# A change to a kernel

A Trainium2 kernel in Tile. Each change is traced through the code before it is run; then its result is given, and at the end why.

## The inputs

From the reference program:

~~~python
D_MODEL = 1024
BATCH = 1
SEQ = 1024
DEPTH = 1
CONV_DIM = D_MODEL
CONV_KERNEL = 31
SSM_EXPAND = 2
SSM_DIM = SSM_EXPAND * D_MODEL
SSM_HEAD_DIM = 64
SSM_HEADS = SSM_DIM // SSM_HEAD_DIM
SSM_GROUPS = 4
SSM_STATE = 128
SSM_CONV = 4
SSM_CHUNK = 128
SSM_BC = 2 * SSM_GROUPS * SSM_STATE
FFN_DIM = 2816
FFN_CONV = 3
DN_ALPHA = (2 * DEPTH) ** 0.25
DN_BETA = (8 * DEPTH) ** -0.25
LN_EPS = 1e-5
RMS_EPS = 1e-5
IN_SIZES = (2 * CONV_DIM, SSM_DIM, SSM_DIM + SSM_BC, SSM_HEADS, D_MODEL, D_MODEL)
IN_DIM = sum(IN_SIZES)
kernel_name = "hybrid_conformer_ssd_deepnorm"
_drawn_inputs = setup_inputs
def setup_inputs(seed: int = 0) -> dict:
    key = jax.random.key(seed)
    ks = jax.random.split(key, 32)
    f32 = jnp.float32
    nrm = lambda k, shape, s: (jax.random.normal(k, shape, f32) * s).astype(f32)
    gain = lambda k, shape: 1.0 + 0.05 * jax.random.normal(k, shape, f32)
    small = lambda k, shape: 0.02 * jax.random.normal(k, shape, f32)
    dt0 = jnp.exp(jax.random.uniform(ks[12], (DEPTH, SSM_HEADS), f32)
                  * (math.log(0.1) - math.log(0.001)) + math.log(0.001))
    return {
        "x": jax.random.normal(ks[0], (BATCH, SEQ, D_MODEL), f32),
        "ln_in_g": gain(ks[1], (D_MODEL,)),
        "ln_in_b": small(ks[2], (D_MODEL,)),
        "w_in": nrm(ks[3], (DEPTH, D_MODEL, IN_DIM), D_MODEL ** -0.5),
        "conv_dw_w": nrm(ks[4], (DEPTH, CONV_KERNEL, CONV_DIM), CONV_KERNEL ** -0.5),
        "conv_dw_b": small(ks[5], (DEPTH, CONV_DIM)),
        "conv_ln_g": gain(ks[6], (DEPTH, CONV_DIM)),
        "conv_ln_b": small(ks[7], (DEPTH, CONV_DIM)),
        "w_conv_out": nrm(ks[8], (DEPTH, CONV_DIM, D_MODEL), DN_BETA * CONV_DIM ** -0.5),
        "ssm_conv_w": nrm(ks[9], (DEPTH, SSM_CONV, SSM_DIM + SSM_BC), SSM_CONV ** -0.5),
        "ssm_conv_b": small(ks[10], (DEPTH, SSM_DIM + SSM_BC)),
        "ssm_dt_bias": dt0 + jnp.log(-jnp.expm1(-dt0)),
        "ssm_a_log": jnp.log(jax.random.uniform(ks[13], (DEPTH, SSM_HEADS), f32, 1.0, 16.0)),
        "ssm_d": gain(ks[14], (DEPTH, SSM_HEADS)),
        "ssm_norm_w": gain(ks[15], (DEPTH, SSM_DIM)),
        "w_ssm_out": nrm(ks[16], (DEPTH, SSM_DIM, D_MODEL), DN_BETA * SSM_DIM ** -0.5),
        "w_o": nrm(ks[17], (DEPTH, D_MODEL, D_MODEL), DN_BETA * D_MODEL ** -0.5),
        "ln1_g": gain(ks[18], (DEPTH, D_MODEL)),
        "ln1_b": small(ks[19], (DEPTH, D_MODEL)),
        "w_ffn_up": nrm(ks[20], (DEPTH, D_MODEL, 2 * FFN_DIM), DN_BETA * D_MODEL ** -0.5),
        "ffn_dw_w": nrm(ks[21], (DEPTH, FFN_CONV, 2 * FFN_DIM), FFN_CONV ** -0.5),
        "ffn_dw_b": small(ks[22], (DEPTH, 2 * FFN_DIM)),
        "w_ffn_down": nrm(ks[23], (DEPTH, FFN_DIM, D_MODEL), DN_BETA * FFN_DIM ** -0.5),
        "ln2_g": gain(ks[24], (DEPTH, D_MODEL)),
        "ln2_b": small(ks[25], (DEPTH, D_MODEL)),
    }
def setup_inputs(seed=0):
    import zlib
    import numpy as np
    out = dict(_drawn_inputs(seed))
    spreads = {}
    factors = {'ln_in_b': 2.68,
     'conv_dw_b': 8.0,
     'conv_ln_g': 8.0,
     'conv_ln_b': 43.425,
     'ssm_conv_b': 8.0,
     'ssm_d': 8.0,
     'ssm_norm_w': 6.706,
     'ln1_b': 2.833,
     'ffn_dw_b': 8.0,
     'ln2_b': 2.812}
    for name, (base, spread) in spreads.items():
        noise = np.random.default_rng([zlib.crc32(name.encode()), seed]).standard_normal(out[name].shape)
        drawn = base * np.exp(spread * noise) if base else spread * noise
        out[name] = __import__('jax').numpy.asarray(drawn.astype(out[name].dtype))
    for name, factor in factors.items():
        out[name] = (out[name] * factor).astype(out[name].dtype)
    return out
~~~

## The kernel

This version passes the check below. Parts that the changes do not touch are left out, as marked.

~~~python
from contextlib import ExitStack
import concourse.bass as bass
import concourse.tile as tile
from concourse import mybir
from concourse.masks import make_identity, make_lower_triangular, make_upper_triangular
from concourse._compat import with_exitstack
F32 = mybir.dt.float32
F32R = mybir.dt.float32r
AF = mybir.ActivationFunctionType
ALU = mybir.AluOpType
AX = mybir.AxisListType
PSUM = bass.MemoryType.PSUM
DRAM = bass.MemoryType.DRAM
P = 128
D = 1024
T = 1024
HALF = 512
KD = D // P
FF = 2816
NF = FF // P
KC = 31
HEADS = 32
GROUPS = 4
HP = 64
ALPHA = 2.0 ** 0.25
EPS = 1e-5
PC_DTB = 0
PC_CW = 1
PC_CB = PC_CW + 8 * KC
PC_LG = PC_CB + 8
PC_LB = PC_LG + 8
PC_SW = PC_LB + 8
PC_SB = PC_SW + 24 * 4
PC_FW = PC_SB + 24
PC_FB = PC_FW + 44 * 3
PC_SD = PC_FB + 44
PC_NW = PC_SD + 16
PC_N = PC_NW + 16
RW_ING, RW_INB, RW_1G, RW_1B, RW_2G, RW_2B = (i * D for i in range(6))
RW_AL = 6 * D
RW_N = RW_AL + HEADS
CT_A, CT_G, CT_X, CT_B, CT_C, CT_GA, CT_GB, CT_Z = 0, 8, 16, 32, 36, 40, 48, 56
CT_N = 72
# ... lines 44 to 59 left out
):
    nc = tc.nc
    V, A, G, TE, SY = nc.vector, nc.scalar, nc.gpsimd, nc.tensor, nc.sync
    def pool(name, bufs=1, **kw):
        return tc.tile_pool(name=name, bufs=bufs, reuse_waits="tile", **kw)
    const = ctx.enter_context(tc.tile_pool(name="const", bufs=1))
    big = ctx.enter_context(tc.tile_pool(name="big", bufs=2))
    wst = ctx.enter_context(tc.tile_pool(name="wst", bufs=3))
    wsp = ctx.enter_context(tc.tile_pool(name="wsp", bufs=3))
    dram = ctx.enter_context(tc.tile_pool(name="scr", bufs=1, space=DRAM))
    pacc = ctx.enter_context(tc.tile_pool(name="pacc", bufs=4, space=PSUM))
    psm = ctx.enter_context(tc.tile_pool(name="psm", bufs=4, space=PSUM))
    n_ps = [0]
    def bank(which):
        n_ps[0] += 1
        pl, tag = (pacc, "acc") if which else (psm, "sm")
        return pl.tile([P, 512], F32, tag=tag, name=f"{tag}{n_ps[0]}")
    ident = const.tile([P, P], F32, name="ident")
# ... lines 78 to 80 left out
    upper = statep.tile([P, P], F32, name="upper")
    make_upper_triangular(nc, upper, 1.0, diag=True)
    later = statep.tile([P, P], F32, name="later")
    make_lower_triangular(nc, later, 1.0, diag=False)
    ones = statep.tile([P, P], F32, name="ones")
    V.memset(ones, 1.0)
    mean_w = const.tile([P, P], F32, name="mean_w")
    V.memset(mean_w, 1.0 / D)
    eps = const.tile([P, 1], F32, name="eps")
    V.memset(eps, EPS)
    quads = const.tile([P, HEADS], F32, name="quads")
# ... lines 92 to 94 left out
    pc = const.tile([P, PC_N + 80], F32, name="pc")
    a_log = statep.tile([P, HEADS], F32, name="a_log")
    u_halo = statep.tile([P, 24, 3], F32, name="u_halo")
    G.memset(u_halo, 0.0)
    v_halo = statep.tile([P, 8, KC - 1], F32, name="v_halo")
    G.memset(v_halo, 0.0)
    states = [statep.tile([P, HALF], F32, name=f"state{g}") for g in range(GROUPS)]
    dts = [statep.tile([P, 4, HEADS], F32, name=n) for n in ("dtv", "wds")]
    edc = statep.tile([P, 2, 4, HEADS], F32, name="edc")
    acs = statep.tile([P, 4, HEADS], F32, name="acs")
    h_scr = [dram.tile([HALF, D], F32, name=f"h_scr{i}") for i in range(2)]
    h1_scr = dram.tile([T, D], F32, name="h1_scr")
    first_scr = [dram.tile([2, P, HALF], F32, name=f"first_scr{j}") for j in range(NF)]
    NK = NF // 2
    b11_scr = [dram.tile([P, HALF], F32, name=f"b11_scr{k}") for k in range(NK)]
    t1_scr = [dram.tile([P, HALF], F32, name=f"t1_scr{k}") for k in range(NK)]
    b2_scr, t32_scr = (
        [dram.tile([P, T], F32, name=f"{n}_scr{k}") for k in range(NK)] for n in ("b2", "t32")
    )
    acs_scr = [dram.tile([P, P], F32, name=f"acs_scr{i}") for i in range(2)]
    nrm_scr = [dram.tile([4, P], F32, name=f"nrm_scr{i}") for i in range(2 * GROUPS)]
    c_scr = [dram.tile([8, P, HALF], F32, name=f"c_scr{i}") for i in range(2)]
    g_scr = [dram.tile([8, P, HALF], F32, name=f"g_scr{i}") for i in range(2)]
    low_scr = {
        ct: dram.tile([P, D], F32, name=f"low_scr{ct}")
# ... lines 120 to 122 left out
    y_scr = [dram.tile([8, P, HALF], F32, name=f"y_scr{i}") for i in range(2)]
    def weights(src, name, keep=None, kept=None):
        with tc.high_priority(offset=4000):
            st = wst.tile([P, D], F32, tag="st", name=f"st_{name}")
            SY.dma_start(st, src)
            w = wsp.tile([P, 2, D], F32R, tag="w", name=f"w_{name}")
# ... lines 129 to 138 left out
    def col_weights(hh, ct):
        scr = low_scr.get(ct)
        return weights(
            wcol[ct], f"c{hh}_{ct}", None if hh else scr, scr if hh else None
        )
    def big_tile(name):
        return big.tile([P, 2, KD, HALF], F32R, tag="big", name=name)
    def mm3(ps, wa, xa, start, stop, more=False):
        TE.matmul(ps, wa(0), xa(0), start=start, stop=False, skip_group_check=more)
        TE.matmul(ps, wa(0), xa(1), start=False, stop=False, skip_group_check=more)
        TE.matmul(ps, wa(1), xa(0), start=False, stop=stop, skip_group_check=more)
    def project(ps, w, xs):
        for k in range(KD):
            mm3(
                ps,
                lambda i: w[:, i, k * P : (k + 1) * P],
                lambda i: xs[:, i, k, :],
                k == 0,
                k == KD - 1,
            )
    def split_to(dst, j, src):
        A.copy(dst[:, 0, j, :], src)
        V.tensor_tensor(
            out=dst[:, 1, j, :], in0=src, in1=dst[:, 0, j, :].bitcast(F32), op=ALU.subtract
        )
    def transpose_to(dst, src, t, k0, n):
        for q in range(0, n, 4):
            pt = bank(0)
            for i in range(4):
                TE.transpose(
                    pt[:, i * P : (i + 1) * P], src[:, (q + i) * P : (q + i + 1) * P], ident
                )
            pv = pt.rearrange("p (k t) -> p k t", k=4)
            hi = dst[:, 0, k0 + q : k0 + q + 4, t * P : (t + 1) * P]
            lo = dst[:, 1, k0 + q : k0 + q + 4, t * P : (t + 1) * P]
            A.copy(hi, pv)
            V.tensor_tensor(out=lo, in0=pv, in1=hi.bitcast(F32), op=ALU.subtract)
    def row(pl, start, n, name, tag=None, eng=SY):
        r = pl.tile([P, n], F32, tag=tag or name, name=name)
        eng.dma_start(r, prow[start : start + n].partition_broadcast(P))
        return r
    def ln_part(pl, t, st, q):
        V.bn_stats(out=st[:, q, :], in_=t[:, q * 512 : (q + 1) * 512])
    def ln_stats(pl, tiles, name, sts=None):
        n = len(tiles)
        mv = pl.tile([P, n, 2], F32, tag="ln_mv", bufs=2, name=f"mv_{name}")
        rs = pl.tile([P, n], F32, tag="ln_rs", bufs=2, name=f"rs_{name}")
        for i, t in enumerate(tiles):
            if sts:
                st = sts[i]
            else:
                st = pl.tile([P, 2, 6], F32, tag="ln_st", bufs=2, name=f"st_{name}{i}")
                for q in range(2):
                    ln_part(pl, t, st, q)
            V.bn_aggr(out=mv[:, i, :], in_=st)
        A.activation(out=rs, in_=mv[:, :, 1], func=AF.Sqrt, bias=eps)
        V.reciprocal(out=rs, in_=rs)
        return mv, rs
    def ln_apply(t, mv, rs, i, g, b):
        V.scalar_tensor_tensor(
            out=t, in0=t, scalar=mv[:, i, 0:1], in1=g, op0=ALU.subtract, op1=ALU.mult
        )
        V.scalar_tensor_tensor(
            out=t, in0=t, scalar=rs[:, i : i + 1], in1=b, op0=ALU.mult, op1=ALU.add
        )
    def warm(n):
        with tc.high_priority(offset=6000):
            pt = bank(0)
            for i in range(n):
                q = i % 4 * P
                TE.transpose(pt[:, q : q + P], ident, ident)
    def ln_in_first():
        hT = big_tile("hT0")
        with pool("lnin0", side="right") as pl:
            xts, gb = [], []
            for t in range(4):
                with tc.high_priority(offset=6000 if t < 2 else 3500):
                    xt = pl.tile([P, D], F32, tag="x", bufs=4, name=f"x0_{t}")
                    SY.dma_start(xt, x[t * P : (t + 1) * P, :])
                    xts.append(xt)
                    if t == 0:
                        for i, n in enumerate(("in_g", "in_b")):
                            gb.append(pl.tile([P, D], F32, name=n))
# ... lines 222 to 231 left out
    def ln_in_second(pl):
        hT = big_tile("hT1")
        gb = [pl.tile([P, D], F32, tag=tag, name=f"in1_{tag}") for tag in ("stats", "sq")]
        for i in range(2):
            G.dma_start(gb[i], gin[i])
        for t in range(4):
            xt = pl.tile([P, D], F32, tag=f"c{t}", name=f"x1_{t}")
# ... lines 239 to 244 left out
    def time_steps(pl, hh, ps):
        dtc = pl.tile([P, HALF], F32, tag="rstd", name=f"dtc{hh}")
# ... lines 247 to 258 left out
        work = pl.tile([P, 8 * P], F32, tag="m", name=f"sp{hh}")
# ... lines 260 to 297 left out
        by_head = pl.tile([P, P], F32, tag="cbm", name=f"sp_rows{hh}")
# ... lines 299 to 308 left out
    def column(hh, hT, ct):
        ps = bank(1)
        project(ps, col_weights(hh, ct), hT)
        return ps
    def dt_columns(hh, hT):
        with tc.high_priority(offset=4000):
            st = wst.tile([P, D], F32, tag="st", name=f"st_dt{hh}")
# ... lines 316 to 331 left out
    def first_columns(hh, hT, cts):
# ... lines 333 to 336 left out
        for q in range(2):
            ts = slice(q * 256, (q + 1) * 256)
            for n, (i, j) in enumerate(((0, 0), (1, 0), (0, 1))):
                for w, ps in zip(ws, pss):
                    for k in range(KD):
                        TE.matmul(
                            ps[:, ts],
                            w[:, i, k * P : (k + 1) * P],
                            hT[:, j, k, ts],
                            start=n == 0 and k == 0,
                            stop=n == 2 and k == KD - 1,
                        )
        return [dt_columns(hh, hT)] + pss
    def conv4(pl, hh, ps, j, o=None):
        u = pl.tile([P, HALF + 3], F32, tag="u", bufs=3, name=f"u{hh}_{j}")
        if o is None:
            o = pl.tile([P, HALF], F32, tag="xbc", bufs=4, name=f"xbc{hh}_{j}")
# ... lines 354 to 370 left out
    def glu(pl, hh, hT, i):
# ... lines 372 to 376 left out
        v = pl.tile([P, HALF + KC - 1], F32, tag="v", bufs=4, name=f"v{hh}_{i}")
        s = pl.tile([P, HALF], F32, tag="sig", name=f"sig{hh}_{i}")
# ... lines 379 to 384 left out
    def conv31(pl, hh, vs):
        accs = {}
        for i, v in vs:
            wc = PC_CW + i * KC
            c = statep.tile([P, HALF], F32, tag="c", bufs=2, name=f"c{hh}_{i}")
# ... lines 390 to 412 left out
    def z_gate(pl, hh, hT, g):
        zs = pl.tile([P, 4, HALF], F32, tag="zs", bufs=2, name=f"zs{hh}_{g}")
        for i in range(4):
            A.activation(out=zs[:, i, :], in_=column(hh, hT, CT_Z + 4 * g + i), func=AF.Silu)
        return zs
    def ssd_group(pl, hh, g, xT, BT, CT, zs):
        S = states[g]
        h8 = slice(8 * g, 8 * g + 8)
        def heads(t):
            return t.rearrange("p (h q) -> p h q", h=8)
        def per_head(t):
            return t.unsqueeze(2).to_broadcast([P, 8, HP])
        ssum = pl.tile([P, HALF], F32, tag="ssum", name=f"ssum{hh}_{g}")
        for c in range(4):
            nm = f"{hh}_{g}_{c}"
            cs = slice(c * P, (c + 1) * P)
            first = hh == 0 and c == 0
            last = hh == 1 and c == 3
            ab = pl.tile([P, 8, P], F32, tag="ab", name=f"ab{nm}")
            r = c * HEADS + 8 * g
# ... lines 433 to 443 left out
            m = pl.tile([P, 8, P], F32, tag="m", name=f"m{nm}")
# ... lines 445 to 453 left out
            if not first:
                ce = pl.tile([P, 8, P], F32, tag="ce", name=f"ce{nm}")
# ... lines 456 to 459 left out
            cbm = pl.tile([P, P], F32, tag="cbm", name=f"cbm{nm}")
            V.tensor_mul(cbm, pb[:, P : 2 * P], upper)
            xs = pl.tile([P, HALF], F32, tag="xs", name=f"xs{nm}")
# ... lines 463 to 465 left out
            if not last:
                xsd = pl.tile([P, HALF], F32, tag="xsd", name=f"xsd{nm}")
# ... lines 468 to 470 left out
                bt = pl.tile([P, P], F32, tag="bt", name=f"bt{nm}")
# ... lines 472 to 504 left out
            sq = pl.tile([P, 4, P], F32, tag="sq", name=f"sq{nm}")
# ... lines 506 to 508 left out
        def scaled():
            rstd = pl.tile([P, HALF], F32, tag="rstd", name=f"rstd{hh}_{g}")
            rows = pl.tile([P, P], F32, tag="rows", name=f"rows{hh}_{g}")
# ... lines 512 to 536 left out
        def parts(yT):
            ks = slice((g % 2) * 4, (g % 2) * 4 + 4)
            hi, lo = yT[:, 0, ks], yT[:, 1, ks]
            for n in (slice(0, 2), slice(2, 4)):
                A.copy(hi[:, n], xT[:, n])
                V.tensor_tensor(
                    out=lo[:, n], in0=xT[:, n], in1=hi[:, n].bitcast(F32), op=ALU.subtract
                )
        return scaled, parts
    def ssm_out_first(pl, hh, yT):
        for j in range(8):
            w = weights(wssm[j, 0], f"so{hh}_{j}")
            ps = bank(1)
            project(ps, w, yT)
            y = pl.tile([P, HALF], F32, tag="ya", bufs=2, name=f"ya{hh}_{j}")
            A.copy(y, ps)
            SY.dma_start(y_scr[hh][j], y)
    def gate_first(pl, hh, hT, js):
        for j in js:
            pg = bank(1)
            project(pg, col_weights(hh, CT_GA + j), hT)
            ga = pl.tile([P, HALF], F32, tag="ya", bufs=2, name=f"gt{hh}_{j}")
            A.activation(out=ga, in_=pg, func=AF.Sigmoid)
            SY.dma_start(g_scr[hh][j], ga)
    def mixers(hh, hT):
        pre = first_columns(hh, hT, (CT_B, CT_C, CT_X))
        with pool(f"mixers{hh}") as pl:
            time_steps(pl, hh, pre[0])
            scaled = parts = None
            for g in range(GROUPS):
                BT = conv4(pl, hh, column(hh, hT, CT_B + g) if g else pre[1], 16 + g)
                CT = conv4(pl, hh, column(hh, hT, CT_C + g) if g else pre[2], 20 + g)
                xT = pl.tile([P, 4, HALF], F32, tag="x4", bufs=2, name=f"x4_{hh}_{g}")
# ... lines 570 to 593 left out
    def combine(hh, hT, yT, accs):
        with pool(f"comb{hh}") as pl:
            mb, gbs = [], []
            def gate():
                j = len(gbs)
                pg = bank(1)
                project(pg, weights(wcol[CT_GB + j], f"gb{hh}_{j}"), hT)
                gb = pl.tile([P, HALF], F32, tag="gate", bufs=3, name=f"gb{hh}_{j}")
                A.activation(out=gb, in_=pg, func=AF.Sigmoid)
                gbs.append(gb)
            gate()
            for j in range(8):
                if j < 7:
                    gate()
                ya = pl.tile([P, HALF], F32, tag="yb", bufs=2, name=f"yb{hh}_{j}")
# ... lines 609 to 611 left out
                m = pl.tile([P, HALF], F32, tag=f"mb{j}", name=f"mb{hh}_{j}")
# ... lines 613 to 615 left out
            with tc.high_priority(offset=900):
                cs = []
                for i in range(8):
# ... lines 619 to 621 left out
                    if i % 2 == 0:
                        pair = pl.tile([P, 2, HALF], F32, tag=f"c{i // 2}", name=f"cc{hh}_{i}")
                    SY.dma_start(pair[:, i % 2, :], c_scr[hh][i])
                    cs.append(pair[:, i % 2, :])
                stats = pl.tile([P, 2, HALF], F32, tag="stats", name=f"stats{hh}")
                squares = pl.tile([P, 2, HALF], F32, tag="sq", name=f"csq{hh}")
# ... lines 628 to 646 left out
                sT = pl.tile([P, 2, KD, HALF], F32R, tag="sT", name=f"sT{hh}")
# ... lines 648 to 658 left out
            for j in range(8):
                ga = pl.tile([P, HALF], F32, tag="gate", bufs=3, name=f"gl{hh}_{j}")
# ... lines 661 to 667 left out
    def out_proj(pl, rs, hh, mixT):
# ... lines 669 to 672 left out
        sts = [pl.tile([P, 2, 6], F32, name=f"st_o{hh}_{t}") for t in range(4)]
        for q in range(2):
            pss = [bank(1) for _ in range(4)]
            for kp in range(4):
                w = weights(wo[q, kp], f"wo{hh}_{q}_{kp}")
                for t in range(4):
                    for k in range(2):
                        mm3(
                            pss[t],
                            lambda i: mixT[:, i, 2 * kp + k, t * P : (t + 1) * P],
                            lambda i: w[:, i, k * HALF : (k + 1) * HALF],
                            kp == 0 and k == 0,
                            kp == 3 and k == 1,
                        )
            for t in range(4):
# ... lines 688 to 695 left out
    def out_proj_pairs(pl, rs, mixT, g, b, done):
        for t in range(4):
            SY.dma_start(rs[t], h_scr[1][t * P : (t + 1) * P, :])
        for pair in range(2):
            ts = (2 * pair, 2 * pair + 1)
            pss = {(t, q): bank(1) for t in ts for q in range(2)}
            for kp in range(4):
                for q in range(2):
                    w = weights(wo[q, kp], f"wo1_{pair}_{q}_{kp}")
                    for t in ts:
                        for k in range(2):
                            mm3(
                                pss[t, q],
                                lambda i: mixT[:, i, 2 * kp + k, t * P : (t + 1) * P],
                                lambda i: w[:, i, k * HALF : (k + 1) * HALF],
                                kp == 0 and k == 0,
                                kp == 3 and k == 1,
                            )
            for t in ts:
# ... lines 715 to 723 left out
    def product(ps, w, xs, first):
        for k in range(4):
            mm3(
                ps,
                lambda i: w(i)[:, k * P : (k + 1) * P],
                lambda i: xs(i)[:, k, :],
                first and k == 0,
                k == 3,
                not first,
            )
    def split_pair(pl, src, name, n=D, bufs=None, tag="w"):
        w = pl.tile([P, 2, n], F32R, tag=tag, bufs=bufs, name=f"w_{name}")
        A.copy(w[:, 0, :], src)
        V.tensor_tensor(out=w[:, 1, :], in0=src, in1=w[:, 0, :].bitcast(F32), op=ALU.subtract)
        return w
    def ffn_blocks(tp, qp, mixT):
        g, b = row(tp, RW_1G, D, "ln1_g"), row(tp, RW_1B, D, "ln1_b")
        rows = [tp.tile([P, D], F32, tag="row", bufs=3, name=f"r{t}") for t in range(4)]
        for t in range(4):
            SY.dma_start(rows[t], h1_scr[t * P : (t + 1) * P, :])
        def by_channels(r):
            pv = []
            for q in range(2):
                pt = bank(0)
                for i in range(4):
                    c = (4 * q + i) * P
                    TE.transpose(pt[:, i * P : (i + 1) * P], r[:, c : c + P], ident)
                pv.append(pt.rearrange("p (k t) -> p k t", k=4))
            return pv
        def parts(dst, src):
            A.copy(dst(0), src)
            V.tensor_tensor(out=dst(1), in0=src, in1=dst(0).bitcast(F32), op=ALU.subtract)
        b1 = big_tile("h1b1")
        raw = tp.tile([P, KD, HALF], F32, name="h1raw")
# ... lines 758 to 763 left out
        sums = [qp.tile([P, 2, 4, HALF], F32R, name=f"h1s{i}") for i in (1, 2, 3)]
        rest = [tp.tile([P, D], F32, tag="row", bufs=3, name=f"r{4 + t}") for t in range(4)]
        b2, kept = [], []
        def block_sums(t):
# ... lines 768 to 771 left out
            t0, t1, t2 = (
                tp.tile([P, 4, P], F32, tag=f"ts{i}", bufs=n, name=f"ts{i}_{t}")
# ... lines 774 to 801 left out
    def up_first(qp, bl, j):
        w = weights(wup[2 * j], f"ue{j}")
        ps = bank(1)
        for q, block in enumerate(("b11", "b21")):
            product(ps, lambda i: w[:, i, q * HALF : (q + 1) * HALF], bl[block], q == 0)
            f = qp.tile([P, HALF], F32, tag="first", bufs=4, name=f"first{q}_{j}")
            A.copy(f, ps)
            A.dma_start(first_scr[j][q], f)
    def up_weights(upp, j):
        with tc.high_priority(offset=2000):
            r1, r2 = (
                wst.tile([P, D], F32, tag="st", name=f"r{n}{j}")
                if j % 2 or not j
                else upp.tile([P, D], F32, tag="raw", bufs=2, name=f"r{n}{j}")
# ... lines 816 to 820 left out
            s3 = upp.tile([P, HALF], F32, tag="s3", name=f"s3_{j}")
# ... lines 822 to 826 left out
            w10 = split_pair(wsp, r2, f"s10_{j}")
            w3 = split_pair(upp, s3, f"s3_{j}", HALF, 2)
        return w24, w10, w3
    def up_rest(upp, bl, j, before):
        w24, w10, w3 = up_weights(upp, j)
        ug, uv = (
            upp.tile([P, T + 32], F32, tag="u", bufs=3, name=f"f{n}{j}") for n in ("ug", "uv")
        )
        s = upp.tile([P, HALF], F32, tag="s", bufs=2, name=f"s{j}")
        SY.dma_start(s, first_scr[j][0])
        SY.dma_start(ug[:, 2 : 2 + HALF], first_scr[j][1])
        G.memset(ug[:, :2], 0.0)
        G.memset(uv[:, :2], 0.0)
        ps, pz = bank(0), bank(0)
        early, late = slice(2, 2 + HALF), slice(2 + HALF, 2 + T)
        seeded = j > 1
        if seeded:
            A.copy(ps, s)
        product(ps, lambda i: w24[:, i, :HALF], bl["t2"], not seeded)
        if not seeded:
            V.tensor_tensor(out=ps, in0=s, in1=ps, op=ALU.add)
        A.copy(s, ps)
        product(pz, lambda i: w3[:, i], bl["t3"], True)
        product(ps, lambda i: w10[:, i, :HALF], bl["t1"], False)
        A.copy(uv[:, late], ps)
        V.tensor_tensor(out=uv[:, late], in0=pz, in1=uv[:, late], op=ALU.subtract)
        product(pz, lambda i: w10[:, i, HALF:], bl["t4"], False)
        V.tensor_tensor(out=uv[:, early], in0=pz, in1=s, op=ALU.subtract)
        product(ps, lambda i: w24[:, i, HALF:], bl["b22"], False)
        A.copy(ug[:, late], ps)
        os = []
        j = j // 2 + j % 2 * NK
        for jj, u in ((j, ug), (NF + j, uv)):
            o = upp.tile([P, T], F32, tag="o", bufs=3, name=f"fo{jj}")
            wc = PC_FW + 3 * jj
            A.activation(
                out=o, in_=u[:, 2 : 2 + T], func=AF.Identity, scale=pc[:, wc + 2 : wc + 3]
            )
            for k in range(2):
                V.scalar_tensor_tensor(
                    out=o,
                    in0=u[:, k : k + T],
                    scalar=pc[:, wc + k : wc + k + 1],
                    in1=o,
                    op0=ALU.mult,
                    op1=ALU.add,
                )
            os.append(o)
        og, ov = os
        A.activation(out=og, in_=og, func=AF.Silu, bias=pc[:, PC_FB + j : PC_FB + j + 1])
        V.scalar_tensor_tensor(
            out=ov,
            in0=ov,
            scalar=pc[:, PC_FB + NF + j : PC_FB + NF + j + 1],
            in1=og,
            op0=ALU.add,
            op1=ALU.mult,
        )
        early, late = slice(0, HALF), slice(HALF, T)
        if j < NK:
            G.dma_start(b11_scr[j], ov[:, early])
            return ov
        G.dma_start(b2_scr[j - NK], ov)
        a, b, t = before, ov, og
        V.tensor_tensor(out=t[:, early], in0=a[:, late], in1=b[:, late], op=ALU.subtract)
        V.tensor_tensor(out=a[:, late], in0=a[:, early], in1=a[:, late], op=ALU.subtract)
        V.tensor_tensor(out=t[:, late], in0=t[:, early], in1=a[:, early], op=ALU.subtract)
        G.dma_start(t32_scr[j - NK], t)
        G.dma_start(t1_scr[j - NK], a[:, late])
    def down(upp, dp):
        LAST = 8
        X, Y = [bank(1) for _ in range(4)], [bank(0) for _ in range(4)]
        def flat_big(name):
            return big_tile(name).bitcast(F32).rearrange("p i k t -> p (i k t)")
        kept, rows = flat_big("c3"), flat_big("rows")
        c3 = [kept[:, k * HALF : (k + 1) * HALF] for k in range(NK)]
        c4 = [dp.tile([P, HALF], F32, name=f"c4_{k}") for k in range(NK - 1)]
        c4.append(upp.tile([P, HALF], F32, tag="s3", name="c4_last"))
        rs = [rows[:, t * D : (t + 1) * D] for t in range(8)]
        sts = [dp.tile([P, 2, 6], F32, name=f"st_f{t}") for t in range(8)]
        g, b = (dp.tile([P, D], F32, name=n) for n in ("ln2_g", "ln2_b"))
        def load_rows():
            for t in range(8):
                G.dma_start(rs[t], h1_scr[t * P : (t + 1) * P, :])
            for r, start in ((g, RW_2G), (b, RW_2B)):
                G.dma_start(r, prow[start : start + D].partition_broadcast(P))
        E, L = slice(0, HALF), slice(HALF, D)
        def add(dst, x, y):
            V.tensor_tensor(out=dst, in0=x, in1=y, op=ALU.add)
        n_steps, n_raw, n_other = 0, 0, 0
        def raw(name):
            nonlocal n_raw
            n_raw += 1
            pl, tag, bufs = ((wst, "st", 3), (upp, "raw", 2))[n_raw % 5 in (1, 3)]
            return pl.tile([P, D], F32, tag=tag, bufs=bufs, name=f"{name}_{n_raw}")
        last = []
        def load(p, k):
            nonlocal n_steps, n_other
            a11, a21, a12, a22 = (wdown[h * NK + k, :, cs] for h in range(2) for cs in (E, L))
            x = (
                b11_scr[k],
                b2_scr[k][:, E],
                t32_scr[k][:, L],
                t32_scr[k][:, E],
                t1_scr[k],
                b2_scr[k][:, E],
                b2_scr[k][:, L],
            )[p]
            with tc.high_priority(offset=4000):
                st = raw("dr")
                w_st = st[:, E]
                SY.dma_start(st[:, L], x)
                w_of = (a11, a12, a22, None, a21, a22, None)[p]
                if w_of is not None:
                    SY.dma_start(w_st, w_of)
                o_of = (a21, a22, None, None, a22, t32_scr[k][:, L], None)[p]
                if o_of is not None:
                    n_other += 1
                    pl, tag = ((dp, "other"), (upp, "s"))[n_other % 2]
                    other = pl.tile([P, HALF], F32, tag=tag, bufs=2, name=f"do{p}_{k}")
                    G.dma_start(other, o_of)
                if p < 2:
                    add((c3, c4)[p][k], w_st, other)
                elif p == 2:
                    add(w_st, w_st, c3[k])
                elif p == 3:
                    w_st = c3[k]
                    add(c4[k], c4[k], c3[k])
                elif p == 4:
                    add(w_st, w_st, other)
                elif p == 5:
                    add(st[:, L], st[:, L], other)
                else:
                    w_st = c4[k]
                if p == 6 and k >= NK - 4:
                    if not last:
                        last.append(big_tile("last").rearrange("p i k t -> p (i k t)"))
                    w = last[0][:, (k - NK + 4) * 2 * D : (k - NK + 5) * 2 * D]
                    w = w.rearrange("p (i n) -> p i n", i=2)
                else:
                    own = n_steps % 2 and n_steps > 2
                    w = (dp if own else wsp).tile(
                        [P, 2, D], F32R, tag="w", bufs=3, name=f"w_dn{p}_{k}"
                    )
                cuts = ((slice(0, D), st),) if w_st is not c3[k] and w_st is not c4[k] else (
                    (E, w_st), (L, st[:, L])
                )
                for cs, src in cuts:
                    A.copy(w[:, 0, cs], src)
                    V.tensor_tensor(
                        out=w[:, 1, cs], in0=src, in1=w[:, 0, cs].bitcast(F32), op=ALU.subtract
                    )
            n_steps += 1
            return w
        def block(ps, w, t, first, k):
            mm3(
                ps,
                lambda i: w[:, i, HALF + t * P : HALF + (t + 1) * P],
                lambda i: w[:, i, :HALF],
                first and k == 0,
                k == NK - 1,
                not first,
            )
        def own(ps, r, cs, op):
            V.scalar_tensor_tensor(out=r[:, cs], in0=r[:, cs], scalar=ALPHA, in1=ps, op0=ALU.mult, op1=op)
        def more(ps, r, cs, op):
            V.tensor_tensor(out=r[:, cs], in0=r[:, cs], in1=ps, op=op)
        def one(t):
            own(X[t], rs[t], E, ALU.add)
        def two(t):
            more(Y[t], rs[t], E, ALU.add)
            ln_part(dp, rs[t], sts[t], 0)
        def six(t):
            own(X[t], rs[t], L, ALU.subtract)
        def seven(t):
            own(Y[t], rs[4 + t], L, ALU.add)
        def five(t):
            more(X[t], rs[4 + t], L, ALU.subtract)
            ln_part(dp, rs[4 + t], sts[4 + t], 1)
        def four(t):
            more(Y[t], rs[t], L, ALU.add)
            ln_part(dp, rs[t], sts[t], 1)
            ln_out(upp, t, rs[t], g, b, sts[t])
        def three(t):
            own(X[t], rs[4 + t], E, ALU.add)
            ln_part(dp, rs[4 + t], sts[4 + t], 0)
            ln_out(upp, 4 + t, rs[4 + t], g, b, sts[4 + t])
        products = (
            (X, True, one),
            (Y, True, two),
            (X, False, six),
            (Y, True, seven),
            (X, False, five),
            (Y, False, four),
            (X, False, three),
        )
        for p, (banks, first, then) in enumerate(products):
            end = NK - LAST if p == 6 else NK
            for k in range(end):
                w = load(p, k)
                for t in range(4):
                    block(banks[t], w, t, first, k)
            if p == 0:
                load_rows()
            ws = {k: load(p, k) for k in range(end, NK)}
            for t in range(4):
                for k in ws:
                    block(banks[t], ws[k], t, first, k)
                then(t)
    def ln_out(dp, t, r, g, b, st):
        with tc.high_priority(offset=200 if t == 7 else 0):
            mv, rstd = ln_stats(dp, [r], f"f{t}", [st])
            halves = [slice(q * HALF, (q + 1) * HALF) for q in range(2)]
            for cs in halves:
                ln_apply(r[:, cs], mv, rstd, 0, g[:, cs], b[:, cs])
                SY.dma_start(out[t * P : (t + 1) * P, cs], r[:, cs])
    warm(75)
    hT = ln_in_first()
    yT, accs = mixers(0, hT)
    mixT, hT = combine(0, hT, yT, accs)
    with pool("rows0") as pl:
        rs = [pl.tile([P, D], F32, name=f"r0_{t}") for t in range(4)]
        out_proj(pl, rs, 0, mixT)
        for t in range(4):
            SY.dma_start(h1_scr[t * P : (t + 1) * P, :], rs[t])
    yT, accs = mixers(1, hT)
    mixT, _ = combine(1, hT, yT, accs)
    state_stack.close()
    ffn_stack = ExitStack()
    qp = ffn_stack.enter_context(pool("ffq", side="right"))
    with pool("trans") as tp:
        bl = ffn_blocks(tp, qp, mixT)
    n_first = 0
    def firsts_to(n):
        nonlocal n_first
        while n_first < min(n, NF):
            up_first(qp, bl, n_first)
            n_first += 1
    LEAD = 8
    firsts_to(LEAD)
    upp = ctx.enter_context(pool("up"))
    before = None
    for j in range(NF):
        firsts_to(LEAD + (j + 1) * (NF - LEAD) // (NF - 1))
        before = up_rest(upp, bl, j, before)
    ffn_stack.close()
    dp = ctx.enter_context(pool("down", side="right"))
    down(upp, dp)
_OUT = "out_0_dram"
def _pack(inputs):
    import numpy as np
    a = {k: np.asarray(v) for k, v in inputs.items()}
    def cols(w):
        n = w.shape[1] // P
        return w.reshape(w.shape[0] // P, P, n, P).transpose(2, 1, 0, 3)
    def flat(w):
        return np.ascontiguousarray(w).reshape(*w.shape[:-2], w.shape[-2] * w.shape[-1])
    w_in = a["w_in"][0]
    o = np.cumsum([0, D, D, 2 * D, 2 * D, 512, 512, HEADS, D, D])
    part = [w_in[:, o[i] : o[i + 1]] for i in range(9)]
    ca, cg, cz, cx, cb, cc, cdt, cga, cgb = part
    wcol = np.concatenate([flat(cols(w)) for w in (ca, cg, cx, cb, cc, cga, cgb, cz)])
    def rows(w, n):
        kt = w.shape[0] // P
        return flat(w.reshape(kt // 2, 2, P, n, HALF).transpose(3, 0, 2, 1, 4))
    def chan(v):
        return v.reshape(*v.shape[:-1], v.shape[-1] // P, P)
    def taps(w):
        c = chan(w)
        return c.transpose(2, 1, 0).reshape(P, -1)
    dtb = np.concatenate([a["ssm_dt_bias"][0], np.zeros(P - HEADS, np.float32)])[:, None]
    pcol = np.concatenate(
        [
            dtb,
            taps(a["conv_dw_w"][0]),
            chan(a["conv_dw_b"][0]).T,
            chan(a["conv_ln_g"][0]).T,
            chan(a["conv_ln_b"][0]).T,
            taps(a["ssm_conv_w"][0]),
            chan(a["ssm_conv_b"][0]).T,
            taps(a["ffn_dw_w"][0]),
            chan(a["ffn_dw_b"][0]).T,
            chan(np.repeat(a["ssm_d"][0], HP)).T,
            chan(a["ssm_norm_w"][0]).T,
        ],
        axis=1,
    )
    prow = np.concatenate(
        [
            a["ln_in_g"],
            a["ln_in_b"],
            a["ln1_g"][0],
            a["ln1_b"][0],
            a["ln2_g"][0],
            a["ln2_b"][0],
            a["ssm_a_log"][0],
        ]
    )
    wssm = cols(a["w_ssm_out"][0])
    wssm = flat(wssm.reshape(8, P, 2, 8, P).transpose(0, 2, 1, 3, 4))
    up_order = [i * NF + h * (NF // 2) + k for k in range(NF // 2) for h in range(2) for i in range(2)]
    packed = {
        "x": a["x"][0],
        "wcol": wcol,
        "wdt": cdt.reshape(KD, P, HEADS).transpose(1, 0, 2),
        "wconv": flat(cols(a["w_conv_out"][0])),
        "wssm": wssm,
        "wo": rows(a["w_o"][0], 2),
        "wup": flat(cols(a["w_ffn_up"][0]))[up_order],
        "wdown": a["w_ffn_down"][0].reshape(NF, P, D),
        "pcol": pcol,
        "prow": prow,
        "gin": np.stack([np.broadcast_to(a[n], (P, D)) for n in ("ln_in_g", "ln_in_b")]),
    }
    return {k: np.ascontiguousarray(v) for k, v in packed.items()}
def kernel(**inputs):
    import concourse.bacc as bacc
    from concourse.bass_utils import run_bass_kernel_spmd
    arrays = _pack(inputs)
    nc = bacc.Bacc("TRN2", target_bir_lowering=False, num_devices=1)
    args = [
        nc.dram_tensor(k, v.shape, mybir.dt.from_np(v.dtype), kind="ExternalInput").ap()
        for k, v in arrays.items()
    ]
    args.append(nc.dram_tensor(_OUT, (T, D), F32, kind="ExternalOutput").ap())
    with tile.TileContext(nc, schedule_with_timeline_sim=True) as tc:
        kernel_body(tc, *args)
    r = run_bass_kernel_spmd(nc, [arrays], core_ids=[0])
    return r.results[0][_OUT].reshape(1, T, D)
~~~

## The check

Each version is built for the chip and then run in the instruction-level simulator with its race detector on. The run must end, and the outputs must be finite and agree with the reference within bounds. A version can fail by a data race, a semaphore race, a deadlock, NaN or inf, wrong values, a read of memory that it has not written, or a refusal by the build. The simulator fills memory that was never written with NaN and refuses most reads of bytes that still belong to an earlier tile. Tile gives a tile its slot at its first write; tiles of one tag take their slots in the order in which the code first writes them, while other ready work may be reordered; a deadlock over slots is found when the kernel is built. The race detector takes semaphore waits and drains, with what follows from them, as order. Queue order serves between TensorE's matmuls and transposes, except in the row-tile case below; on another engine it does not order a compute instruction's write after an earlier compute instruction's read, whatever the distance. It also counts as data races, when nothing orders them, two engines on one PSUM bank and 32-partition quadrant, reads included; two matmuls from different row tiles of one tiling mode into one bank and quadrant; and two Pool instructions in which different Q7 cores both read or both write the same 16 partitions, the cores being counted from each operand's start partition. A wait on an engine's compute instruction covers its earlier compute instructions. Most reads of SBUF or PSUM bytes last written under another tensor's name are refused, padding included.

## Change 1, to the kernel above

~~~diff
--- before.py
+++ after.py
@@ -1024,15 +1024,19 @@
             end = NK - LAST if p == 6 else NK
             for k in range(end):
                 w = load(p, k)
+                if p == 1 and k == 2:
+                    load_rows()
+                if p == 1 and k == 7:
+                    for t in range(4):
+                        one(t)
                 for t in range(4):
                     block(banks[t], w, t, first, k)
-            if p == 0:
-                load_rows()
             ws = {k: load(p, k) for k in range(end, NK)}
             for t in range(4):
                 for k in ws:
                     block(banks[t], ws[k], t, first, k)
-                then(t)
+                if p:
+                    then(t)
     def ln_out(dp, t, r, g, b, st):
         with tc.high_priority(offset=200 if t == 7 else 0):
             mv, rstd = ln_stats(dp, [r], f"f{t}", [st])
~~~

### Trace

1. Hunks in order.
 - Inside the `k` loop, after `w = load(p, k)`: at `p == 1 and k == 2`, `load_rows()` is called. It touches the `rows` tile (tag `big`, bufs 2), `g`, `b` in `dp`, the Pool DMA queue, `h1_scr` and `prow`.
 - At `p == 1 and k == 7`, `one(t)` for t = 0..3. It touches PSUM `X[0..3]` and columns `E` of `rs[0..3]`.
 - The `load_rows()` after the `p == 0` loop goes.
 - `then(t)` becomes `if p: then(t)`, which drops `one` at the end of `p == 0`.

2. Are the new places reached exactly once? NK = 22 // 2 = 11. For p = 1, `end = NK - LAST if p == 6 else NK` gives 11, so k runs 0..10. k = 2 and k = 7 each occur once. `ws` is `range(11, 11)`, empty, for p = 0 and 1. At p = 0 the tail loop now does nothing. At p = 1 `then` is `two`. Each of `one` and `two` still runs four times. Closed by the range.

3. Who writes `rs` before `one`? `G.dma_start(rs[t], h1_scr[...])` for t = 0..7 is traced at (1,2), `one` at (1,7). `own` reads `r[:, cs]` with cs = E, 512 of the 1024 columns that the DMA fills. The slice is a view of the same `rows` tile, so the read is a tracked RAW with a wait on DMA completion. `rs[4..7]` are first read in `seven` at p = 3; `g` and `b` in `ln_out` at p = 5. Nothing reads any of them at p = 0 or at (1,0) to (1,2). No unwritten bytes are read.

4. Does X still hold product 0 at (1,7)? Product 0 writes X with start at k = 0 and stop at k = 10. Product 1 has `banks` = Y, so `block(banks[t], ...)` never touches X. The next writer of X is product 2, traced after (1,7), with `first` False: start stays False and it adds. Read by VectorE leaves the data and, as the Trainium skill's PSUM page says, the `has_written` bits alone. Product 2 therefore adds onto product 0's sum as before, and `six` sees X0 + X2.

5. Could product 2 reach X before `one` has read it? The TensorE write to X[t] is a WAR on the VectorE read of the same tile, and `one` precedes it in the traced code. The framework emits that wait. The loads of p = 2 run early through `high_priority(offset=4000)`, but the blocks are outside that context and depend on X in any case.

6. PSUM bank conflict: `one` reads X while TensorE writes Y. X is four `acc` tiles and Y four `sm` tiles, each [P, 512] F32, exactly 2 KiB, one bank each. The eight are distinct banks, so the overlap is legal. `own` takes one PSUM input (`in1=ps`) and one SBUF input, legal for VectorE.

7. Order on `rs[t][:, E]`: `one` computes ALPHA * r + X, then `two` adds Y, then `ln_part(..., 0)` reads E. `one` at k = 7 precedes `two` after k = 10. The same arithmetic in the same order; no rounding change.

8. Slots of tag `big`: who comes first? `c3` is first written at load(0,0) by `add((c3, c4)[p][k], ...)`, `rows` at `load_rows`, `last` at load(6,7), since `k >= NK - 4`. The sequence c3, rows, last is unchanged. `rows` needs the slot of a tile from the earlier phases; its readers all precede `down`. `last` needs one of c3 or rows to end: c3's last reads are load(3,10), which depends on neither `last` nor product 6. Does a cycle form with `rows`? Its first write waits on no later instruction, so none does.

9. Pool queue neighbours: the ten row and gain DMAs now follow `G.dma_start(other, ...)` of load(1,2), and the `other` loads for k = 3..10 may be ahead or behind. An `other` load waits for an earlier `add` that frees its slot (tags `other` and `s`, bufs 2). Those adds read `w_st` and `other` only, never `rs`. At the other end, VectorE may have `one` queued behind adds of load(1,k); `one` waits for the row DMAs and product 0, neither of which needs a later VectorE result. Even if loads for p = 2 were hoisted past it, they use c3, staging and the split-weight tiles `w`, never `rs` or X. No circular wait appears.

10. `g` and `b` in `dp` take space used by the closed `ffn_stack`. Their first write moves later, and tile sizes and counts are the same, so there is no space growth. The waits on old owners are still generated at that write.

11. The left-out body of `weights` and the unseen `big` tiles of `ffn_blocks` do not bear on this, since their uses precede `down`. The riskiest new access is the read of X[t] at (1,7) amid product 1; it is closed by `(Y, True, two)`, which keeps TensorE off X until product 2, with that write tracked against the read. The forecast is a pass.

Verdict before the run: it passes the check (chance of passing: 95 in 100).

### Result

The version passed the check.

## Why change 1 passed

A near version read memory that it had not written, or went out of bounds:

~~~text
RuntimeError: Attempt to read data for sbuf tensor rows_14233 (id: 1402) accessed memory that's potentially conflicting with
  - h1b2_11029 (line 145, id: 1064)
~~~

From that version to this one:

~~~diff
--- before.py
+++ after.py
@@ -1027,4 +1027,7 @@
                 if p == 1 and k == 2:
                     load_rows()
+                if p == 1 and k == 7:
+                    for t in range(4):
+                        one(t)
                 for t in range(4):
                     block(banks[t], w, t, first, k)
@@ -1033,5 +1036,6 @@
                 for k in ws:
                     block(banks[t], ws[k], t, first, k)
-                then(t)
+                if p:
+                    then(t)
     def ln_out(dp, t, r, g, b, st):
         with tc.high_priority(offset=200 if t == 7 else 0):
~~~

The weak point was a read of `rows` before anything wrote it. `load_rows()` now stands at `p == 1 and k == 2`, while `one(t)` calls `own(X[t], rs[t], E, ALU.add)`, which reads `rs[t]`, a slice of `rows`. That read must be traced after the load.

The near version had moved `load_rows()` but still ended every product with a bare `then(t)`. At p = 0 that is `one`, so `own` on `rs[0..3]` was traced before the first `G.dma_start(rs[t], ...)`. The message says that `rows_14233` was read over memory conflicting with `h1b2_11029`, so the bytes still belonged to an earlier tile. It does not print the reading instruction; `one(0)` at p = 0 is the likely one.

Two edits mend this: `if p:` guards `then(t)` and so removes the early read, and `if p == 1 and k == 7:` puts the dropped calls back, `one(t)` four times, after the load and before `two(t)` adds Y. X may wait that long because product 1 writes only Y, and product 2, the next writer of X, is traced after `one`. The deciding rule, that the simulator refuses most reads of bytes that still belong to an earlier tile, comes from the check's text and the message.

On a chip. No chip run of this version is shown, and a pass in the simulator leaves that open.

The trace in hindsight. Step 3 decided it: load at (1,2), `one` at (1,7), and no reader at p = 0. Step 2 supplied the other half by counting one call of `one` per t. Steps 4 to 7 soundly close the longer wait of X and the order of the adds. Step 11 ranks the read of X[t] as the riskiest access, whereas the near run shows the read of `rs[t]` as the one that breaks. Step 8's claim that the readers of the earlier `big` tile precede `down` follows from the printed order of calls, in which `down(upp, dp)` is the last; the message names `h1b2` as a tile whose bytes `rows` takes. The pass settles, in the simulator and the build, the slot cycle asked about in step 8 and the circular wait in step 9.

To carry over. When a load into a tile is moved later across loop trips, list every deferred call, such as a `then(t)` table entry, that reads the tile, and check that each is traced after the load's new place. If the reader moves too, check that the PSUM sums it reads have no new writer in between.
